# A change to a kernel

A Trainium2 kernel in raw Bass. Each change is traced through the code before it is run; then its result is given, and at the end why.

## The inputs

From the reference program:

~~~python
D_MODEL = 1024
BATCH = 1
SEQ = 256
DEPTH = 2
N_EVEN = (DEPTH + 1) // 2
N_ODD = DEPTH // 2
DN_ALPHA = (2.0 * DEPTH) ** 0.25
DN_BETA = (8.0 * DEPTH) ** -0.25
LN_EPS = 1e-5
NEG = -1e30
Q_BLOCK = 128
GM_WIDTH = D_MODEL // 2
GM_GROUPS = 4
GM_GROUP_DIM = GM_WIDTH // GM_GROUPS
GM_CHUNK = 128
MLA_HEADS = 8
MLA_NOPE = 64
MLA_ROPE = 32
MLA_V = 64
MLA_Q_RANK = D_MODEL // 4
MLA_KV_RANK = D_MODEL // 8
ROPE_BASE = 10000.0
AB_IN = 2 * GM_WIDTH + MLA_Q_RANK + MLA_KV_RANK + MLA_ROPE
AB_MIX = GM_WIDTH + MLA_HEADS * MLA_V
AB_SPLITS = (GM_WIDTH, 2 * GM_WIDTH, 2 * GM_WIDTH + MLA_Q_RANK,
             2 * GM_WIDTH + MLA_Q_RANK + MLA_KV_RANK)
NSA_HEADS = 16
NSA_GROUPS = 2
NSA_HPG = NSA_HEADS // NSA_GROUPS
NSA_DH = 64
NSA_CMP_LEN = 32
NSA_CMP_STRIDE = 16
NSA_CMP_HIDDEN = 256
NSA_SEL_LEN = 64
NSA_TOPK = 8
NSA_SEL_QBLOCK = 64
NSA_WINDOW = 512
NSA_BRANCHES = 3
NSA_KV = NSA_GROUPS * NSA_DH
C_MIX = NSA_HEADS * NSA_DH
NSA_FORCE = 1e4
MOE_GROUPS = 4
def setup_inputs(seed=0):
    out = dict(first_inputs(seed))
    for name, value in second_inputs(seed + 1).items():
        if name != "x":
            out[name + "_2"] = value
    return out
def setup_inputs(seed=0):
    import zlib
    import numpy as np
    out = dict(_drawn_inputs(seed))
    spreads = {}
    factors = {'ab_gm_ln_b': 7.038,
     'ab_mla_q_norm': 5.566,
     'ab_mla_kv_norm': 3.625,
     'c_cmp_pos': 3.972,
     'c_gate_b': 5.108,
     'moe_b_rg': 5.027,
     'moe_b_re': 5.488,
     'norm_mix_2': 7.652,
     'norm_ffn_2': 3.483,
     'attn_q_norm_2': 8.0,
     'attn_k_norm_2': 8.0,
     'moe_b_rg_2': 7.678,
     'moe_b_re_2': 6.547,
     'final_norm_2': 2.834}
    for name, (base, spread) in spreads.items():
        noise = np.random.default_rng([zlib.crc32(name.encode()), seed]).standard_normal(out[name].shape)
        drawn = base * np.exp(spread * noise) if base else spread * noise
        out[name] = __import__('jax').numpy.asarray(drawn.astype(out[name].dtype))
    for name, factor in factors.items():
        out[name] = (out[name] * factor).astype(out[name].dtype)
    return out
~~~

## The kernel

This version passes the check below. Parts that the changes do not touch are left out, as marked.

~~~python
from contextlib import ExitStack
import numpy as np
import concourse.bass as bass
from concourse import mybir
F32 = mybir.dt.float32
I32 = mybir.dt.int32
ALU = mybir.AluOpType
ACT = mybir.ActivationFunctionType
AX = mybir.AxisListType
P = 128
D = 1024
TOK = 256
TT = TOK // P
KC = D // P
NEG = -1e30
RING = 6
DEEP = 9
SLOT = 4096
FILL = 32
NG, EPG = 4, 8
NE = NG * EPG
CAP = 32
SIDE = P // CAP
ROUNDS = NE // SIDE
MAXPASS = TOK // CAP
START = 1
# ... lines 27 to 30 left out
FN1, FN2 = D // 4, D // 2
ALPHA = (2.0 * 2) ** 0.25
LN_EPS, RMS_EPS = 1e-5, 1e-6
CONSTS = 9
class Phase:
    def __init__(self, kind, layer, fn=0):
        self.kind, self.layer, self.fn = kind, layer, fn
        self.slot0 = 0
        self.moe = 0
        self.xt = 0
        self.h = 0
        self.ln = 0
# ... lines 43 to 47 left out
def run_parts(fn, i):
    if fn == FN1:
# ... lines 50 to 55 stand in the diff
def ring_places(plan):
    places = []
    last = {}
    uses = [0] * DEEP
    for ph in plan:
        if ph.kind == "moe":
            own = sorted(range(RING), key=lambda i: last.get(i, -1))
            lent = list(range(RING, DEEP))
            order = own[:4] + lent + own[4:] if ph.fn == FN1 else own[:4] + lent[:2] + own[4:] + lent[2:]
            for i in lent:
# ... lines 66 to 73 stand in the diff
    return places
def moe_slots(fn):
    return (2 * D * fn * SIDE + fn * D * SIDE) // (P * SLOT)
def build_model(nc, a, out, plan):
    at = ring_places(plan)
    with ExitStack() as ctx:
        def sb(name, shape, dt=F32):
            return ctx.enter_context(nc.sbuf_tensor(name, shape, dt))
        def sem(name):
            return ctx.enter_context(nc.semaphore(name))
        ring = sb("ring", [P, RING, SLOT])
        X = sb("X", [P, TT, D])
        XT = sb("XT", [P, KC, TOK])
        HM = sb("HM", [P, TT, D])
        gain = sb("gain", [P, D])
        shift = sb("shift", [P, D])
        mod = sb("mod", [P, 6 * D])
        mod_rows = sb("mod_rows", [P, 512])
        select = sb("select", [P, 16])
        early_rows = sb("early", [P, D])
# ... lines 94 to 96 left out
        work = sb("work", [P, 11248])
        wr = sb("wr", [P, KC, 4 + NE])
        br = sb("br", [4 + NE, 1])
        ident = sb("ident", [P, P])
        ones = sb("ones", [P, P])
        zeros = sb("zeros", [P, P])
        before = sb("before", [P, P])
# ... lines 104 to 107 left out
        stat = sb("stat", [P, 64])
# ... lines 109 to 111 left out
        acc = ctx.enter_context(nc.psum_tensor("acc", [P, TT, D], F32))
        pa = ctx.enter_context(nc.psum_tensor("pa", [P, 2, 512], F32))
        pb = ctx.enter_context(nc.psum_tensor("pb", [P, 2, 512], F32))
# ... lines 115 to 118 left out
        freed = sem("slot_freed")
        h_ready = sem("h_ready")
        xt_ps = sem("xt_ps")
        xt_ready = sem("xt_ready")
        vec = sem("vec_step")
# ... lines 124 to 129 stand in the diff
        var_ready = sem("var_ready")
        rstd_ready = sem("rstd_ready")
        mix_done = sem("mix_done")
        small = sem("small_loaded")
        result_ready = sem("result_ready")
        out_done = sem("out_done")
        phase_done = sem("phase_done")
        S = {}
# ... lines 138 to 148 left out
        def slot(q):
            i = at[q].slot
            return ring[:, i, :] if i < RING else lent[i - RING]
# ... lines 152 to 160 left out
        def bc(v, shape):
            return v.to_broadcast(shape)
# ... lines 163 to 165 left out
            def take(self, *shape, rows=P):
                n = 1
                for s in shape:
                    n *= s
                v = self.t[0:rows, self.at:self.at + n]
                self.at += n
                assert self.at <= self.t.shape[1], (self.at, self.t.shape)
                if len(shape) == 1:
                    return v
                names = " ".join(f"d{i}" for i in range(len(shape)))
                return v.rearrange(f"p ({names}) -> p {names}", **{f"d{i}": s for i, s in enumerate(shape) if i})
# ... lines 177 to 180 left out
        def by_chunk(v):
            return v[:, :, :].rearrange("p a (k c) -> p (a k) c", c=P)
        def input_wait(eng, ph, t=TT - 1):
# ... lines 184 to 188 left out
        def transpose_tensor(pe, src, ph=None):
            for t in range(TT):
                if ph:
                    input_wait(pe, ph, t)
                dst = by_chunk((pa, pb)[t])
                for k in range(KC):
                    last = nc.tensor.transpose(dst[:, k, :], src[:, t, k * P:(k + 1) * P], ident[:, :])
                last.then_inc(xt_ps, 1)
        def transpose_scalar(act, n, dst):
            act.wait_ge(xt_ps, 2 * n + 1)
            nc.scalar.copy(dst[:, :, 0:P], by_chunk(pa)).then_inc(xt_ready, 1)
        def transpose_vector(dve, n, dst):
            dve.wait_ge(xt_ps, 2 * n + 2)
            nc.vector.tensor_copy(dst[:, :, P:TOK], by_chunk(pb)).then_inc(xt_ready, 1)
        def gain_pool(pool, n, g, b=None):
# ... lines 204 to 209 left out
            pool.dma_start(shift[:, :], b.partition_broadcast(P)).then_inc(ln_loaded, 16)
        class Tally:
            def __init__(self):
                self.n = 0
# ... lines 214 to 223 stand in the diff
                pool.wait_ge(eps_added, n)
# ... lines 225 to 234 stand in the diff
        def ln_vector(dve, ph, link, mixed=False):
            dve.wait_ge(ln_loaded, 32 * (ph.ln + 1))
# ... lines 237 to 254 left out
        def mod_of(i):
            return mod[:, i * D:(i + 1) * D]
        def square_scalar(act, x, col, to=junk, ready=var_ready):
            nc.scalar.activation(to, x, ACT.Square, scale=float(D) ** -0.5, accum_out=stat[:, col:col + 1]).then_inc(squared, 1)
            act.wait_ge(squared, squares.next())
            act.sem_inc(ready, 1)
        def squares_scalar(act, first, to=junk):
            for t in range(TT):
                act.wait_ge(x_ready, first + t + 1)
                square_scalar(act, X[:, t, :], 32 + t, to)
        def scale_vector(dve, ln, link, which):
# ... lines 266 to 274 stand in the diff
                to = by_partition(to, FN2)
                halves = [(x[:, h], s[:, h], m[:, h], to[:, h]) for h in range(FN2 // FN1)]
# ... lines 277 to 283 left out
            dve.wait_ge(h_ready, h)
        def gated_vector(dve, link, which, t, n):
            link(nc.vector.tensor_tensor(HM[:, t, :], acc[:, t, :], mod_of(which)[:, :], ALU.mult))
            nc.vector.tensor_tensor(X[:, t, :], X[:, t, :], HM[:, t, :], ALU.add).then_inc(x_ready, 1)
# ... lines 288 to 294 stand in the diff
                gated_vector(dve, link, 2, t, ph.x0 + t + 1)
                modulate_vector(dve, link, 3, t, TT * (nxt.h - 1) + t + 1)
        area = Area(work)
# ... lines 298 to 314 left out
        R = [{n: sem(f"{n}{k}") for n in (
            "p_ready", "pw_ready", "rank_next", "gathered", "xg_copied", "pwt_ps", "pwt_copied", "silu_done", "hh_ready", "ht_ps", "ht_copied", "y_copied", "added")} for k in ("", "_x")]
# ... lines 317 to 437 left out
        def round_sync(sp, ph, g, wait_free, fills, slot_of, inc):
            gate, up, down = moe_names(ph)
# ... lines 440 to 442 left out
            rows = SLOT // (2 * SIDE * ph.fn)
            for i in range(n):
                dst = slot_of(i)
                wait_free(i)
                if i < n - n_down:
                    for m, w in enumerate((gate, up)):
# ... lines 449 to 451 left out
                        sp.dma_start(dst[:, m * SLOT // 2:(m + 1) * SLOT // 2].rearrange("p (j f) -> p j f", j=SIDE), src).then_inc(fills(i), inc)
                else:
                    for m in range(2):
# ... lines 455 to 461 stand in the diff
                    for k in range(KC):
                        for j in range(SIDE):
                            if k == 0 and j % 2 == 0:
                                wait_full(2 * m + j // 2)
                            at = j % 2 * RUN + k * fn
# ... lines 467 to 472 stand in the diff
                    s0 = 4 * half + 2 * m
                    for q in range(KC // 2):
                        k = half * KC // 2 + q
                        for j in range(SIDE):
                            if q == 0 and j % 2 == 0:
                                wait_full(s0 + j // 2)
                            at = j % 2 * RUN + q * fn
                            last = nc.tensor.matmul(hbank[m][j * CAP:(j + 1) * CAP, :], m_xg[:, k, j * CAP:(j + 1) * CAP],
                                                    slot_of(s0 + j // 2)[:, at:at + fn], start=(k == 0), stop=(k == KC - 1))
                    last.then_inc(free[0], 2 * free[1])
        def whole_down_tensor(pe, ph, wait_full, free, slot_of):
            n_down = ph.fn // P
            n_up = moe_slots(ph.fn) - n_down
            for c in range(n_down):
                for h in range(2):
                    for j in range(SIDE):
# ... lines 489 to 492 left out
                        last = nc.tensor.matmul(pa[j * CAP:(j + 1) * CAP, h, :], m_ht[:, c, j * CAP:(j + 1) * CAP],
# ... lines 494 to 500 stand in the diff
            n_up = moe_slots(fn) - n_down
            xg_ps = pa[:, :, :].rearrange("p a (k c) -> p (a k) c", c=P)
            hbank = (pb[:, 0, 0:fn], pb[:, 1, 0:fn])
            pe.wait_ge(r["p_ready"], t + 1 + START)
# ... lines 505 to 516 left out
            pe.wait_ge(r["pwt_copied"], t + 1 + START)
# ... lines 518 to 524 stand in the diff
                for q in range(rows):
                    k = c * rows + q
# ... lines 527 to 531 left out
            pe.wait_ge(r["hh_ready"], t + 1 + START)
            for c in range(n_down):
                hh = m_hh[:, c // 2 * FN1:(c // 2 + 1) * FN1].rearrange("p (f c) -> p f c", c=2)[:, :, c % 2]
                last = nc.tensor.transpose(pb[:, 0, c * P:(c + 1) * P], hh, ident[:, :])
# ... lines 536 to 541 stand in the diff
                held = slot_of(n_up + c).rearrange("p (j f) -> p j f", j=SIDE)
# ... lines 543 to 546 left out
                last.then_inc(*free)
            pe.wait_ge(r["y_copied"], 2 * (t + 1) + START)
            for tt in range(TT):
                for h in range(2):
# ... lines 551 to 565 stand in the diff
            shape = [P, TT, SIDE, CAP]
            dve.wait_ge(r["rank_next"], t + START)
            dve.wait_ge(r["gathered"], t + START)
            one = m_p.rearrange("p t (j s) -> p t j s", j=SIDE)
            gated = m_pw.rearrange("p t (j s) -> p t j s", j=SIDE)
            v.tensor_tensor(one, bc(iota[:, :].unsqueeze(1).unsqueeze(1), shape),
                            bc(m_rank[:, :, ex].unsqueeze(3), shape), ALU.is_equal).then_inc(r["p_ready"], 1)
            dve.wait_ge(r["p_ready"], t + 1 + START)
            dve.wait_ge(r["pwt_ps"], t + START)
            v.tensor_tensor(gated, one, bc(m_w[:, :, ex].unsqueeze(3), shape), ALU.mult).then_inc(r["pw_ready"], 1)
            v.tensor_scalar(m_rank[:, :, ex], m_rank[:, :, ex], float(CAP), None, ALU.subtract).then_inc(r["rank_next"], 1)
            dve.wait_ge(r["gathered"], t + 1 + START)
# ... lines 578 to 583 stand in the diff
            dve.wait_ge(r["ht_ps"], t + 1 + START)
            v.tensor_copy(m_ht[:, 0:fn // P, :], pb[:, 0, 0:fn].rearrange("p (c s) -> p c s", s=P)).then_inc(r["ht_copied"], 1)
            freed_all(dve)
            v.tensor_copy(m_yg[:, 4:8, :], pa[:, 1, :].rearrange("p (k c) -> p k c", c=P)).then_inc(r["y_copied"], 1)
# ... lines 588 to 605 left out
        def moe_tensor(pe, ph):
            n = moe_slots(ph.fn)
            router_tensor(pe, ph)
# ... lines 609 to 615 stand in the diff
            unit = UNITS // n
            with pe.If(more > 0):
                pe.wait_ge(R[0]["y_copied"], 2 * ROUNDS * (ph.moe + 1) + START)
# ... lines 619 to 624 left out
        def moe_other(eng, ph, body, last=False):
            n = moe_slots(ph.fn)
            up = n - ph.fn // P
# ... lines 628 to 670 left out
        MODC = 6 * D // 512
        CTXC = 2 * D // 512
# ... lines 673 to 684 stand in the diff
            done = 0
            for l in range(layer + 1):
                for m in range(n % 2, MODC if l < layer else n + 1, 2):
                    done += 32 if l == 0 and m < CTXC else 16
            return done
# ... lines 690 to 693 left out
        def w_mod_sync(sp, ph, layer):
            w = a["w_mod_2"][layer]
            for n in range(MODC):
                q = ph.slot_mod + n
                dst = slot(q).rearrange("p (k c) -> p k c", k=KC)
# ... lines 699 to 705 left out
        def between(block, ph, layer, early):
            def step(eng, i):
                n = early + i // 2
                if i % 2 and n < MODC:
                    block(eng, ph, layer, n, early)
            return step
# ... lines 712 to 729 left out
        def rows_pool(pool, layer, early):
# ... lines 731 to 733 left out
            for n in range(MODC):
                pool.wait_ge(part_copied, MODC * layer + n + 1)
                part = d_part(n, early)
# ... lines 737 to 780 stand in the diff
            for i in range(n):
                dst = slot(q0 + i)[:, 0:kk * width].rearrange("p (k c) -> p k c", k=kk)
# ... lines 783 to 785 left out
        area = Area(work)
        area.at = 6144
# ... lines 788 to 883 left out
                        v.tensor_tensor(sums, sums, sp["gate"](j), ALU.mult).then_inc(s_gated, 1)
# ... lines 885 to 891 left out
        def out_tensor(pe, ph, q0):
# ... lines 893 to 905 left out
            last.then_inc(freed, 1)
            pe.wait_ge(freed, q0 + 2)
            pe.sem_inc(mix_done, 1)
# ... lines 909 to 920 stand in the diff
        g_rope = rope[:, :].rearrange("p (t s a e) -> p t s a e", t=TT, s=2, a=2)
# ... lines 922 to 927 stand in the diff
        q_ready, qt_ps, qt_copied = sem("queries_ready"), sem("queries_t_ps"), sem("queries_t_copied")
# ... lines 929 to 947 left out
        TURN_AT = {5: 0, 6: 1}
        def second_heads(h):
            return acc[:, 0, 512:D].rearrange("p (k c) -> p k c", c=P), g_q[:, 4 * h:4 * h + 4, P:TOK]
        def gqa_sync(sp, ph):
            stream_sync(sp, a["attn_w_qkv_2"][0], ph.slot0, 4, 2, D + 2 * NKV * HD)
# ... lines 953 to 959 stand in the diff
            rows_pool(pool, 1, None)
            next_router_pool(pool, ph)
# ... lines 962 to 982 stand in the diff
                for h in range(2):
                    last = nc.tensor.matmul(acc[:, 1, h * 512:(h + 1) * 512], XT[:, k, 0:P], w_of(k)[:, h * 512:(h + 1) * 512],
# ... lines 985 to 1019 left out
                    last.then_inc(qt_ps, 1)
# ... lines 1021 to 1028 stand in the diff
            nc.scalar.copy(HM[:, 0, :], acc[:, 1, :]).then_inc(q_copied, 1)
            act.wait_ge(kt_ps, 1)
            nc.scalar.copy(g_kt[:, 0:2, :], pa[:, :, :]).then_inc(kt_copied, 1)
# ... lines 1032 to 1037 left out
            def extra(act, i):
                if i in BLOCK_AT:
                    block_scalar(act, ph, 1, BLOCK_AT[i], None)
                if i in TURN_AT:
                    turned, to = second_heads(TURN_AT[i])
                    act.wait_ge(qt_ps, 2 + TURN_AT[i])
                    nc.scalar.mul(to, turned, HD ** -0.5).then_inc(qt_copied, 1)
            att_scalar(act, ph, gqa_spec(extra))
# ... lines 1046 to 1074 stand in the diff
            link(v.tensor_reduce(stat[:, 32:48], sq, AX.X, ALU.add))
            v.tensor_scalar(stat[:, 32:48], stat[:, 32:48], 1.0 / HD, RMS_EPS, ALU.mult, ALU.add).then_inc(var_ready, 1)
# ... lines 1077 to 1128 left out
        area = Area(work)
# ... lines 1130 to 1133 left out
        f_copied = [sem(f"dft_copied{i}") for i in range(2)]
        def fourier_sync(sp, ph):
# ... lines 1136 to 1143 stand in the diff
                    pool.wait_ge(rows_moved[n % 2], rows_count(1, n))
                pool.dma_start(early_rows[:, :].rearrange("p (t n) -> p t n", t=TT), a["dft"].rearrange("(t p) n -> p t n", p=P)).then_inc(f_loaded, 16)
                gain_pool(pool, plan[ph.i + 2].ln, a["norm_mix_2"][1])
        def context_pow(pool):
            pool.wait_ge(cx_var, TT)
            cx = stat[:, 34:34 + TT]
            nc.gpsimd.tensor_scalar(cx, cx, RMS_EPS, None, ALU.add).then_inc(cx_rstd, 1)
            pool.wait_ge(cx_rstd, 1)
            nc.gpsimd.tensor_tensor(cx, cx, half[:, 0:TT], ALU.pow).then_inc(cx_rstd, 1)
# ... lines 1153 to 1155 left out
        def fourier_tensor(pe, ph):
# ... lines 1157 to 1172 left out
                                                f_a[:, 2 * g + i, s * TOK:(s + 1) * TOK], start=(i + s == 0), stop=(i + s == 2))
# ... lines 1174 to 1179 stand in the diff
                nc.scalar.copy(f_a[:, c, 0:TOK], ps[:, 0:TOK])
                nc.scalar.mul(f_a[:, c, TOK:], ps[:, TOK:], -1.0).then_inc(f_copied[1], 1)
            act.wait_ge(f_done, 1)
# ... lines 1183 to 1190 stand in the diff
                dve.wait_ge(f_ps, c + 1)
# ... lines 1192 to 1210 left out
        area = Area(work)
# ... lines 1212 to 1215 left out
        area.at = 8720
# ... lines 1217 to 1232 left out
        area = Area(work)
        area.at = 6144
# ... lines 1235 to 1456 left out
        SH, SG, SD = 16, 2, 64
        CL, CS = 32, 16
        NB = TOK // CS - CL // CS + 1
# ... lines 1460 to 1469 left out
        area = Area(work)
# ... lines 1471 to 1559 left out
            def w_of(k):
                return slot(ph.slot0 + 2 + k // 2)[:, 0:2 * C_IN].rearrange("p (k c) -> p k c", k=2)[:, k % 2, :]
# ... lines 1562 to 1753 left out
        def _(pool):
            tables_pool(pool, Link(pool, poo))
            for ph in plan:
                if ph.kind == "moe":
# ... lines 1758 to 1761 left out
                    else:
# ... lines 1763 to 1770 stand in the diff
                gain_pool(pool, last_ph.ln + 1, a["final_norm_2"])
                tile_pows(pool, RMS_EPS)
        @block.tensor
        def _(pe):
            pe.sem_inc(xfreed, CREDIT)
            for r in R:
                for s in r.values():
                    pe.sem_inc(s, START)
            for ph in plan:
# ... lines 1780 to 1787 stand in the diff
                if ph.kind == "moe":
# ... lines 1789 to 1792 left out
                    transpose_scalar(act, ph.xt, XT)
# ... lines 1794 to 1802 stand in the diff
        def _(dve):
# ... lines 1804 to 1807 left out
            for ph in plan:
# ... lines 1809 to 1820 stand in the diff
                    dict(ab=ab_vector, nsa=nsa_vector, gqa=gqa_vector, fourier=fourier_vector)[ph.kind](dve, ph, link)
                dve.sem_inc(phase_done, 1)
                if ph.i + 1 < len(plan) and ph.fn == FN1 and plan[ph.i + 1].kind == "mod":
                    dve.sem_inc(x_ready, TT)
            if final:
                dve.wait_ge(ln_loaded, 32 * (last_ph.ln + 2))
                for t in range(TT):
                    rstd_wait(dve)
                    nc.vector.scalar_tensor_tensor(X[:, t, :], X[:, t, :], stat[:, 32 + t:33 + t], gain[:, :], ALU.mult, ALU.mult).then_inc(result_ready, 1)
# ... lines 1830 to 1836 stand in the diff
        block1 = kind in ("ab", "nsa") or fn == FN1
        if not block1 and kind != "mod":
            h += 1
        ph.narrow = sum(q.fn == FN1 for q in plan)
# ... lines 1841 to 1854 stand in the diff
        ln += kind not in ("mod", "gqa")
        ph.lnh = h
        h += block1
        ph.mix = mix
# ... lines 1859 to 1861 left out
        ph.x0 = x
# ... lines 1863 to 1910 left out
~~~

## The check

Each version is built for the chip and then run in the instruction-level simulator with its race detector on. The run must end, and the outputs must be finite and agree with the reference within bounds. A version can fail by a data race, a semaphore race, a deadlock, NaN or inf, wrong values, a read of memory that it has not written, or a refusal by the build. The simulator fills memory that was never written with NaN and refuses most reads of bytes that still belong to an earlier tile. The race detector takes semaphore waits and drains, with what follows from them, as order. Queue order serves between TensorE's matmuls and transposes, except in the row-tile case below; on another engine it does not order a compute instruction's write after an earlier compute instruction's read, whatever the distance. It also counts as data races, when nothing orders them, two engines on one PSUM bank and 32-partition quadrant, reads included; two matmuls from different row tiles of one tiling mode into one bank and quadrant; and two Pool instructions in which different Q7 cores both read or both write the same 16 partitions, the cores being counted from each operand's start partition. A wait on an engine's compute instruction covers its earlier compute instructions. Most reads of SBUF or PSUM bytes last written under another tensor's name are refused, padding included.

## Change 1, to the kernel above

~~~diff
--- before.py
+++ after.py
@@ -50,6 +50,12 @@
         return [(i // 2, 2 * (i % 2), 0), (i // 2, 2 * (i % 2) + 1, 0)]
     half, w, pair = (i // 4, i // 2 % 2, i % 2) if i < 8 else ((i - 8) // 2, 2, i % 2)
     return [(w, 2 * pair, half), (w, 2 * pair + 1, half)]
+RETIRED = {1: (6, 7, 8), 2: (8,)}
+MOD_ROWS = {1: {0: (12, 13), 1: (14, 15), **{g: (2 * g - 4, 2 * g - 3) for g in range(2, 8)}},
+            2: {g: (2 * g - 2, 2 * g - 1) for g in range(1, 6)}, 3: {0: (10, 11)}}
+ROWS_BY = {"gqa": 16, "fourier": 26}
+def rows_before(moe, g):
+    return sum(len(ns) for m in MOD_ROWS for h, ns in MOD_ROWS[m].items() if (m, h) < (moe, g))
 class Place:
     def __init__(self, slot, use, after):
         self.slot, self.use, self.after = slot, use, after
@@ -66,8 +72,9 @@
                 last.pop(i, None)
         else:
             order = sorted(range(RING), key=lambda i: last.get(i, -1))
+        rest = [i for i in order if i not in RETIRED.get(ph.moe, ())] if ph.kind == "moe" else order
         for n in range(ph.slots()):
-            i = order[n % len(order)]
+            i = order[n] if n < len(order) else rest[(n - len(order)) % len(rest)]
             uses[i] += 1
             places.append(Place(i, uses[i], last.get(i)))
             last[i] = len(places) - 1
@@ -124,6 +131,7 @@
         eps_added = sem("eps_added")
         squared = sem("squared")
         x_ready = sem("x_ready")
+        tile_squares = sem("tile_squares")
         poo = sem("pool_step")
         ln_loaded = sem("ln_loaded")
         ln_used = sem("ln_used")
@@ -214,10 +222,13 @@
             def next(self):
                 self.n += 1
                 return self.n
-        served, awaited, squares = Tally(), Tally(), Tally()
-        def pow_pool(pool, cols, eps=None):
+        served, awaited, squares, varied = Tally(), Tally(), Tally(), Tally()
+        def pow_pool(pool, cols, eps=None, own=None):
             n = served.next()
-            pool.wait_ge(var_ready, n)
+            if own is None:
+                pool.wait_ge(var_ready, varied.next())
+            else:
+                pool.wait_ge(tile_squares, own)
             x = stat[:, cols]
             if eps is not None:
                 nc.gpsimd.tensor_scalar(x, x, eps, None, ALU.add).then_inc(eps_added, 1)
@@ -225,10 +236,8 @@
             else:
                 pool.sem_inc(eps_added, 1)
             nc.gpsimd.tensor_tensor(x, x, half[:, 0:cols.stop - cols.start], ALU.pow).then_inc(rstd_ready, 1)
-        def tile_pows(pool, eps, between=None):
-            for t in range(TT):
-                if t and between:
-                    between(pool)
+        def tile_pows(pool, eps):
+            for t in range(TT):
                 pow_pool(pool, slice(32 + t, 33 + t), eps)
         def rstd_wait(dve):
             dve.wait_ge(rstd_ready, awaited.next())
@@ -266,9 +275,14 @@
             dve.wait_ge(ln_loaded, 32 * (ln + 1))
             link(nc.vector.scalar_tensor_tensor(shift[:, :], mod_of(which + 1), 1.0, gain[:, :], ALU.add, ALU.mult))
             dve.sem_inc(ln_used, 1)
+        def scaled_vector(dve, ln, link, n):
+            dve.wait_ge(row_copied, n)
+            dve.wait_ge(ln_loaded, 32 * (ln + 1))
+            link(nc.vector.scalar_tensor_tensor(mod_of(1), mod_of(1), 1.0, gain[:, :], ALU.add, ALU.mult))
+            dve.sem_inc(ln_used, 1)
         def modulate_vector(dve, link, which, t, h):
             v = nc.vector
-            x, s, m, to = X[:, t, :], shift[:, :], mod_of(which), HM[:, t, :]
+            x, s, m, to = X[:, t, :], shift[:, :] if which == 3 else mod_of(1), mod_of(which), HM[:, t, :]
             halves = [(x, s, m, to)]
             if which == 3:
                 x, s, m = (z.rearrange("p (h f r) -> p h f r", h=FN2 // FN1, f=P) for z in (x, s, m))
@@ -288,7 +302,7 @@
             dve.wait_ge(x_ready, n)
         def mixed_vector(dve, ph, link):
             nxt = plan[ph.i + 1]
-            dve.wait_ge(row_copied, ph.rows0)
+            dve.wait_ge(row_copied, ROWS_BY[ph.kind])
             scale_vector(dve, nxt.ln, link, 3)
             for t in range(TT):
                 dve.wait_ge(mix_done, TT * ph.mix + t + 1)
@@ -455,7 +469,7 @@
                         c = i - (n - n_down)
                         src = down[bass.ds(g * SIDE + m * 2, 2)].rearrange("j (h p c) f -> h c p j f", p=P, c=2)[c // 2, c % 2]
                         sp.dma_start(dst[:, m * SLOT // 2:(m + 1) * SLOT // 2].rearrange("p (j f) -> p j f", j=2), src).then_inc(fills(i), inc)
-        def whole_up_tensor(pe, ph, wait_full, free, slot_of, hbank):
+        def whole_up_tensor(pe, ph, g, wait_full, free, slot_of, hbank):
             fn = ph.fn
             if fn == FN1:
                 for m in range(2):
@@ -467,6 +481,8 @@
                             last = nc.tensor.matmul(hbank[m][j * CAP:(j + 1) * CAP, :], m_xg[:, k, j * CAP:(j + 1) * CAP],
                                                     slot_of(2 * m + j // 2)[:, at:at + fn], start=(k == 0), stop=(k == KC - 1))
                     last.then_inc(free[0], 2 * free[1])
+                    if m == 0:
+                        context_tensor(pe, ph, g)
                 return
             for half in range(2):
                 for m in range(2):
@@ -494,7 +510,7 @@
                                                 slot_of(i)[:, at:at + 512], start=(c == 0), stop=(c == n_down - 1))
                 if c % 2:
                     last.then_inc(free[0], 2 * free[1])
-        def round_tensor(pe, ph, r, t, wait_full, free, slot_of, whole=False):
+        def round_tensor(pe, ph, r, t, wait_full, free, slot_of, whole=False, g=None):
             fn = ph.fn
             rows = SLOT // (2 * SIDE * fn)
             n_down = fn // P
@@ -518,7 +534,8 @@
             pe.wait_ge(r["ht_copied"], t + START)
             pe.wait_ge(r["xg_copied"], 2 * (t + 1) + START)
             if whole:
-                whole_up_tensor(pe, ph, wait_full, free, slot_of, hbank)
+                rows_tensor(pe, ph, g)
+                whole_up_tensor(pe, ph, g, wait_full, free, slot_of, hbank)
             for c in range(0 if whole else n_up):
                 wait_full(c)
                 held = slot_of(c).rearrange("p (m j r f) -> p m j r f", m=2, j=SIDE, r=rows)
@@ -536,6 +553,8 @@
             last.then_inc(r["ht_ps"], 1)
             pe.wait_ge(r["ht_copied"], t + 1 + START)
             if whole:
+                rows_done(pe, ph, g)
+                context_done(pe, ph, g)
                 whole_down_tensor(pe, ph, wait_full, free, slot_of)
             for c in range(0 if whole else n_down):
                 wait_full(n_up + c)
@@ -551,15 +570,19 @@
                     last = nc.tensor.matmul(acc[:, tt, h * 512:(h + 1) * 512], m_pwt[:, tt * P:(tt + 1) * P],
                                             m_yg[:, 4 * h:4 * h + 4, :], start=False, stop=True, skip_group_check=True)
             last.then_inc(r["added"], 1)
-        def round_scalar(act, ph, r, t, freed_gate, freed_all):
+        def round_scalar(act, ph, r, t, g, freed_gate, freed_all):
             fn = ph.fn
             act.wait_ge(r["gathered"], t + 1 + START)
             nc.scalar.copy(m_xg[:, 0:4, :], pa[:, 0, :].rearrange("p (k c) -> p k c", c=P)).then_inc(r["xg_copied"], 1)
+            if r is R[0]:
+                rows_scalar(act, ph, g)
             freed_gate(act)
             nc.scalar.activation(m_silu[:, 0:fn], pb[:, 0, 0:fn], ACT.Silu).then_inc(r["silu_done"], 1)
+            if r is R[0]:
+                context_scalar(act, ph, g)
             freed_all(act)
             nc.scalar.copy(m_yg[:, 0:4, :], pa[:, 0, :].rearrange("p (k c) -> p k c", c=P)).then_inc(r["y_copied"], 1)
-        def round_vector(dve, ph, r, t, g, freed_up, freed_all):
+        def round_vector(dve, ph, link, r, t, g, freed_up, freed_all):
             fn = ph.fn
             v = nc.vector
             ex = bass.ds(g * SIDE, SIDE)
@@ -578,6 +601,8 @@
             v.tensor_copy(m_xg[:, 4:8, :], pa[:, 1, :].rearrange("p (k c) -> p k c", c=P)).then_inc(r["xg_copied"], 1)
             dve.wait_ge(r["pwt_ps"], t + 1 + START)
             v.tensor_copy(m_pwt, pb[:, 1, 0:TOK]).then_inc(r["pwt_copied"], 1)
+            if r is R[0]:
+                rows_vector(dve, ph, link, g)
             dve.wait_ge(r["silu_done"], t + 1 + START)
             freed_up(dve)
             v.tensor_tensor(m_hh[:, 0:fn], m_silu[:, 0:fn], pb[:, 1, 0:fn], ALU.mult).then_inc(r["hh_ready"], 1)
@@ -609,7 +634,7 @@
             for g in range(ROUNDS):
                 q = ph.slot0 + g * n
                 round_tensor(pe, ph, R[0], g + ROUNDS * ph.moe, lambda i: slot_wait(pe, q + i), (freed, 1),
-                             lambda i: slot(q + i), whole=True)
+                             lambda i: slot(q + i), whole=True, g=g)
             pe.wait_ge(extra_ready, ph.moe + 1)
             more = pe.value_load(extra_i[0:1, ph.moe, 0:1], min_val=0, max_val=MAXPASS - 1)
             base = pe.value_load(extra_i[0:1, ph.moe, 1:2], min_val=0, max_val=4 * (MAXPASS - 1))
@@ -673,12 +698,10 @@
         area = Area(work)
         area.at = 8208
         d_cond = area.take(KC, CAP)
-        d_sel = work[:, 6144:6144 + (MODC + CTXC) * P].rearrange("p (n c) -> p n c", c=P)
-        c_mod = work[:, 9200:9200 + 2 * D]
+        c_mod = mod[:, 4 * D:6 * D]
         d_bank = acc[:, 0, 512:D]
         cond_ready, cond_silu = sem("cond_ready"), sem("cond_silu")
-        part_copied, row_ps, row_copied, sel_ready = sem("part_copied"), sem("row_ps"), sem("row_copied"), sem("selectors_ready")
-        work_free = sem("work_free")
+        part_copied, row_ps, row_copied = sem("part_copied"), sem("row_ps"), sem("row_copied")
         bias_loaded = sem("bias_loaded")
         rows_moved = [sem(f"rows_moved{i}") for i in range(2)]
         def rows_count(layer, n):
@@ -737,44 +760,73 @@
                 pool.dma_start(mod_rows[4 * n:4 * n + 4, :], part[0:P:CAP, :]).then_inc(rows_moved[n % 2], 16)
                 if layer == 0 and n < CTXC:
                     pool.dma_start(mod_rows[48 + 4 * n:52 + 4 * n, :], part[1:P:CAP, :]).then_inc(rows_moved[n % 2], 16)
-        N_SHIFT_SCALE = 4
-        def mod_blocks(ph):
-            return [*range(N_SHIFT_SCALE), *(range(MODC, MODC + CTXC) if ph.layer == 0 else ()), *range(N_SHIFT_SCALE, MODC)]
-        def mod_bank(i):
-            return (pa, pb)[i // 2 % 2][:, i % 2, :]
-        def mod_tensor(pe, ph):
-            pe.wait_ge(bias_loaded, 16 * (ph.layer + 1))
-            for n in (MODC - 2, MODC - 1):
-                pe.wait_ge(rows_moved[n % 2], rows_count(ph.layer, n))
-            blocks = mod_blocks(ph)
+        flat_xt = XT[:, 0:4, :].rearrange("p k c -> p (k c)")
+        def rows_tensor(pe, ph, g):
+            blocks = MOD_ROWS.get(ph.moe, {}).get(g, ())
+            if blocks:
+                layer = int(ph.moe > 1)
+                pe.wait_ge(bias_loaded, 16 * (layer + 1))
+                for n in (MODC - 2, MODC - 1):
+                    pe.wait_ge(rows_moved[n % 2], rows_count(layer, n))
             for i, n in enumerate(blocks):
-                if i == 0 or i == N_SHIFT_SCALE:
-                    pe.wait_ge(sel_ready, 2 * ph.layer + 1 + (i > 0))
-                if i >= 4:
-                    pe.wait_ge(row_copied, ph.rows0 + i - 3)
-                nc.tensor.matmul(mod_bank(i), d_sel[:, n, :], mod_rows[:, :], start=True, stop=True).then_inc(row_ps, 1)
-            pe.wait_ge(row_copied, ph.rows0 + len(blocks))
-        flat_xt = XT[:, 0:4, :].rearrange("p k c -> p (k c)")
-        ctx_in = mod[:, 4 * D:6 * D].rearrange("p (t d) -> p t d", t=TT)
-        def mod_scalar(act, ph):
-            act.wait_ge(work_free, ph.layer + 1)
-            for lo, hi in ((0, N_SHIFT_SCALE), (N_SHIFT_SCALE, MODC + CTXC)):
-                nc.scalar.copy(d_sel[:, lo:hi, :], bc(select[:, lo:hi].unsqueeze(2), [P, hi - lo, P])).then_inc(sel_ready, 1)
-            if ph.layer == 0:
+                nc.tensor.matmul(pa[:, i, :], bc(select[:, n:n + 1], [P, P]), mod_rows[:, :], start=True, stop=True).then_inc(row_ps, 1)
+        def rows_done(pe, ph, g):
+            if g in MOD_ROWS.get(ph.moe, {}):
+                pe.wait_ge(row_copied, rows_before(ph.moe, g) + 2)
+        def rows_scalar(act, ph, g):
+            blocks = MOD_ROWS.get(ph.moe, {}).get(g, ())
+            if (ph.moe, g) == (1, 2):
+                act.wait_ge(freed, ph.slot0 + 7)
+            if (ph.moe, g) == (1, 6):
+                act.wait_ge(cx_ready, 1)
+            if (ph.moe, g) == (2, 1):
+                act.wait_ge(freed, ph.slot0 + DEEP)
+            for i, n in enumerate(blocks):
+                act.wait_ge(row_ps, rows_before(ph.moe, g) + i + 1)
+                dst = mod[:, n * 512:(n + 1) * 512] if n < MODC else c_mod[:, (n - MODC) * 512:(n - MODC + 1) * 512]
+                nc.scalar.copy(dst, pa[:, i, :]).then_inc(row_copied, 1)
+            if (ph.moe, g) == (1, 2):
                 act.wait_ge(cx_loaded, 16)
                 for t in range(TT):
-                    square_scalar(act, ctx_in[:, t, :], 34 + t, flat_xt, cx_var)
+                    square_scalar(act, g_cx[:, t, :], 34 + t, work[:, 9200:9200 + D], cx_var)
+            if (ph.moe, g) == (1, 3):
                 act.wait_ge(cx_rstd, 2)
                 for t in range(TT):
-                    nc.scalar.mul(g_cx[:, t, :], ctx_in[:, t, :], stat[:, 34 + t:35 + t]).then_inc(cx_normed, 1)
-            for i, n in enumerate(mod_blocks(ph)):
-                if ph.layer == 1 and i == N_SHIFT_SCALE:
-                    squares_scalar(act, ph.x0 - TT, flat_xt)
-                act.wait_ge(row_ps, ph.rows0 + i + 1)
-                dst = mod[:, n * 512:(n + 1) * 512] if n < MODC else c_mod[:, (n - MODC) * 512:(n - MODC + 1) * 512]
-                nc.scalar.copy(dst, mod_bank(i)).then_inc(row_copied, 1)
-            if ph.layer == 0:
-                squares_scalar(act, ph.x0 - TT, flat_xt)
+                    nc.scalar.mul(g_cx[:, t, :], g_cx[:, t, :], stat[:, 34 + t:35 + t]).then_inc(cx_normed, 1)
+        def rows_vector(dve, ph, link, g):
+            v = nc.vector
+            if (ph.moe, g) == (1, 2):
+                dve.wait_ge(small, ph.small)
+                dve.wait_ge(row_copied, 4)
+                link(v.scalar_tensor_tensor(c_mod[:, D:], c_mod[:, D:], 1.0, early_rows[:, :], ALU.add, ALU.mult))
+            if (ph.moe, g) == (1, 4):
+                dve.wait_ge(row_copied, 8)
+                link(v.scalar_tensor_tensor(mod_of(1), mod_of(1), 1.0, early_rows[:, :], ALU.add, ALU.mult))
+            if ph.moe == 1 and g in (4, 5):
+                t = g - 4
+                dve.wait_ge(cx_normed, TT)
+                link(v.tensor_tensor(g_cx[:, t, :], g_cx[:, t, :], c_mod[:, D:], ALU.mult))
+                link(v.tensor_tensor(g_cx[:, t, :], g_cx[:, t, :], c_mod[:, 0:D], ALU.add))
+                if t == TT - 1:
+                    dve.sem_inc(cx_ready, 1)
+            if (ph.moe, g) == (2, 3):
+                scaled_vector(dve, plan[ph.i + 2].ln, link, rows_before(2, 3))
+        def context_tensor(pe, ph, g):
+            if ph.moe == 1 and g >= ROUNDS - TT:
+                t = g - (ROUNDS - TT)
+                pe.wait_ge(cx_ready, 1)
+                rows_done(pe, ph, g)
+                for k in range(KC):
+                    last = nc.tensor.transpose(by_chunk(pa)[:, k, :], g_cx[:, t, k * P:(k + 1) * P], ident[:, :])
+                last.then_inc(cx_ps, 1)
+        def context_done(pe, ph, g):
+            if ph.moe == 1 and g >= ROUNDS - TT:
+                pe.wait_ge(cx_copied, g - (ROUNDS - TT) + 1)
+        def context_scalar(act, ph, g):
+            if ph.moe == 1 and g >= ROUNDS - TT:
+                t = g - (ROUNDS - TT)
+                act.wait_ge(cx_ps, t + 1)
+                nc.scalar.copy(g_hct[:, :, t * P:(t + 1) * P], by_chunk(pa)).then_inc(cx_copied, 1)
         def weights_of(w, cols, kk, i):
             return w[i * kk * P:(i + 1) * kk * P, cols].rearrange("(k p) c -> p k c", p=P)
         def stream_sync(sp, w, q0, n, kk, width):
@@ -909,12 +961,12 @@
         NH, HD, NKV = 16, 64, 4
         NKEY = 2 * TOK
         area = Area(work)
-        g_cx = area.take(TT, D)
-        g_k = work[:, 0:2048].rearrange("p (t j u e) -> p t j u e", t=4, j=NKV, u=2)
+        g_k = area.take(4, NKV, 2, HD)
+        g_v = area.take(4, NKV * HD)
         g_hct = area.take(KC, TOK)
         g_q = g_hct
-        g_v = area.take(4, NKV * HD)
         g_tmp = area.take(D)
+        g_cx = area.take(TT, D)
         area.at = 8480
         g_root = area.take(48)
         g_turn = area.take(TT, 2, 2, 2, HD // 2)
@@ -922,6 +974,7 @@
         g_kt = work[:, 9200:11248].rearrange("p (j t) -> p j t", j=NKV)
         cx_loaded, cx_var, cx_rstd, cx_normed = sem("context_loaded"), sem("context_squares"), sem("context_rstd"), sem("context_normed")
         cx_ready, q_copied = sem("context_ready"), sem("q_copied")
+        cx_ps, cx_copied, cx_kv = sem("context_t_ps"), sem("context_t_copied"), sem("context_keys_copied")
         g_sq = [shift[:, :], t_e[:, 0, :]]
         kv_done, q_done, q_squared = sem("keys_values_done"), sem("queries_done"), sem("queries_squared")
         k_ready, kt_ps, kt_copied = sem("keys_ready"), sem("keys_t_ps"), sem("keys_t_copied")
@@ -953,7 +1006,8 @@
             w_mod_sync(sp, ph, 1)
             stream_sync(sp, a["attn_w_o_2"][0], ph.slot_mod + MODC, 2, 4, D)
         def gqa_pool(pool, ph):
-            tile_pows(pool, RMS_EPS)
+            for t in range(TT):
+                pow_pool(pool, slice(32 + t, 33 + t), RMS_EPS, t + 1)
             pow_pool(pool, slice(32, 48))
             for t in range(TT):
                 pow_pool(pool, slice(16 * t, 16 * t + 16))
@@ -962,21 +1016,20 @@
         def gqa_tensor(pe, ph):
             def w_of(k):
                 return slot(ph.slot0 + k // 2)[:, 0:3072].rearrange("p (k c) -> p k c", k=2)[:, k % 2, :]
-            transpose_tensor(pe, HM, ph)
-            pe.wait_ge(xt_ready, 2 * (ph.xt + 1))
+            pe.wait_ge(R[0]["y_copied"], 2 * ROUNDS * 2 + START)
             for k in range(KC):
                 if k % 2 == 0:
                     slot_wait(pe, ph.slot0 + k // 2)
                 for t in range(TT):
-                    last = nc.tensor.matmul(acc[:, 0, t * 512:(t + 1) * 512], XT[:, k, t * P:(t + 1) * P], w_of(k)[:, D:D + 512],
+                    last = nc.tensor.matmul(pa[:, t, :], g_hct[:, k, t * P:(t + 1) * P], w_of(k)[:, D:D + 512],
                                             start=(k == 0), stop=(k == KC - 1))
             last.then_inc(kv_done, 1)
-            pe.wait_ge(cx_ready, 1)
-            transpose_tensor(pe, g_cx)
-            pe.wait_ge(xt_ready, 2 * (ph.xt + 2))
+            pe.wait_ge(cx_kv, 2 * TT)
+            transpose_tensor(pe, HM, ph)
+            pe.wait_ge(xt_ready, 2 * (ph.xt + 1))
             for k in range(KC):
                 for t in range(TT):
-                    last = nc.tensor.matmul(pa[:, t, :], g_hct[:, k, t * P:(t + 1) * P], w_of(k)[:, D:D + 512],
+                    last = nc.tensor.matmul(acc[:, 0, t * 512:(t + 1) * 512], XT[:, k, t * P:(t + 1) * P], w_of(k)[:, D:D + 512],
                                             start=(k == 0), stop=(k == KC - 1))
             last.then_inc(kv_done, 1)
             for k in range(KC):
@@ -1021,8 +1074,15 @@
             att_tensor(pe, ph, gqa_spec(extra))
             out_tensor(pe, ph, ph.slot_mod + MODC)
         def gqa_scalar(act, ph):
+            moe = plan[ph.i - 2]
+            for t in range(TT):
+                act.wait_ge(h_ready, TT * moe.lnh + t + 1)
+                square_scalar(act, X[:, t, :], 32 + t, flat_xt, tile_squares)
+            act.wait_ge(kv_done, 1)
+            for t in range(TT):
+                nc.scalar.copy(g_k[:, 2 + t, :, 0, :], pa[:, t, 0:256].rearrange("p (j e) -> p j e", j=NKV)).then_inc(cx_kv, 1)
+                nc.scalar.copy(g_v[:, 2 + t, :], pa[:, t, 256:512]).then_inc(cx_kv, 1)
             transpose_scalar(act, ph.xt, XT)
-            transpose_scalar(act, ph.xt + 1, g_hct)
             cond_scalar(act, ph, 1)
             act.wait_ge(q_done, 1)
             nc.scalar.activation(g_sq[0], acc[:, 1, :], ACT.Square).then_inc(q_squared, 1)
@@ -1046,29 +1106,20 @@
         def gqa_vector(dve, ph, link):
             v = nc.vector
             cond_vector(dve, 1)
-            dve.wait_ge(small, ph.small)
-            dve.wait_ge(row_copied, ph.rows0 - MODC + N_SHIFT_SCALE)
-            link(v.scalar_tensor_tensor(shift[:, :], mod_of(1), 1.0, early_rows[:, :], ALU.add, ALU.mult))
-            link(v.scalar_tensor_tensor(c_mod[:, D:], c_mod[:, D:], 1.0, early_rows[:, :], ALU.add, ALU.mult))
             for t in range(TT):
                 modulate_vector(dve, link, 0, t, TT * (ph.h - 1) + t + 1)
             transpose_vector(dve, ph.xt, XT)
-            dve.wait_ge(cx_normed, TT)
-            for t in range(TT):
-                link(v.tensor_tensor(g_cx[:, t, :], g_cx[:, t, :], c_mod[:, D:], ALU.mult))
-                link(v.tensor_tensor(g_cx[:, t, :], g_cx[:, t, :], c_mod[:, 0:D], ALU.add))
-            dve.sem_inc(cx_ready, 1)
-            transpose_vector(dve, ph.xt + 1, g_hct)
             for w in range(2):
                 for c in range(2):
                     for u in range(2):
                         g = hgain[:, w, :].rearrange("p (a u e) -> p a u e", a=2, u=2)[:, :, u, :]
                         link(v.tensor_tensor(g_turn[:, :, w, c, u, :].rearrange("p t (a e) -> p t a e", a=2), g_rope[:, :, c, :, :],
                                              bc(g.unsqueeze(1), [P, TT, 2, 16]), ALU.mult))
-            for i, bank in enumerate((acc[:, 0, :].rearrange("p (t c) -> p t c", t=TT), pa)):
-                dve.wait_ge(kv_done, i + 1)
-                link(v.tensor_copy(g_k[:, 2 * i:2 * i + 2, :, 0, :], bank[:, :, 0:256].rearrange("p t (j e) -> p t j e", j=NKV)))
-                link(v.tensor_copy(g_v[:, 2 * i:2 * i + 2, :], bank[:, :, 256:512]))
+            own = acc[:, 0, :].rearrange("p (t c) -> p t c", t=TT)
+            dve.wait_ge(kv_done, 2)
+            link(v.tensor_copy(g_k[:, 0:2, :, 0, :], own[:, :, 0:256].rearrange("p t (j e) -> p t j e", j=NKV)))
+            link(v.tensor_copy(g_v[:, 0:2, :], own[:, :, 256:512]))
+            dve.wait_ge(cx_kv, 2 * TT)
             keys = work[:, 0:2048].rearrange("p (n u e) -> p n u e", u=2, e=HD)[:, :, 0, :]
             sq = g_tmp.rearrange("p (h e) -> p h e", e=HD)
             link(v.tensor_tensor(sq, keys, keys, ALU.mult))
@@ -1136,8 +1187,8 @@
             stream_sync(sp, a["fourier_w_o_2"][0], ph.slot0, 2, 4, D)
         def ahead_pool(pool, ph):
             if plan[ph.i + 1].layer == 0:
-                pool.wait_ge(phase_done, ph.i)
-                pool.dma_start(ctx_in, a["ctx_2"][0].rearrange("(t p) d -> p t d", p=P)).then_inc(cx_loaded, 16)
+                pool.wait_ge(freed, ph.slot0 + 6)
+                pool.dma_start(g_cx, a["ctx_2"][0].rearrange("(t p) d -> p t d", p=P)).then_inc(cx_loaded, 16)
             else:
                 pool.wait_ge(cx_ready, 1)
                 for n in (MODC - 2, MODC - 1):
@@ -1174,6 +1225,7 @@
             last.then_inc(f_done, 1)
             out_tensor(pe, ph, ph.slot0)
         def fourier_scalar(act, ph):
+            squares_scalar(act, ph.x0 - TT, flat_xt)
             for c in range(1, KC, 2):
                 act.wait_ge(f_ps, c + 1)
                 ps = (pa, pb)[c // 2 % 2][:, c % 2, :]
@@ -1183,8 +1235,6 @@
             nc.scalar.copy(XT[:, 0:4, :], acc[:, 0, :].rearrange("p (k c) -> p k c", c=TOK)).then_inc(s_out, 1)
         def fourier_vector(dve, ph, link):
             v = nc.vector
-            dve.wait_ge(row_copied, ph.rows0 - MODC + N_SHIFT_SCALE)
-            scale_vector(dve, ph.ln, link, 0)
             for t in range(TT):
                 modulate_vector(dve, link, 0, t, TT * (ph.h - 1) + t + 1)
             for c in range(0, KC, 2):
@@ -1763,8 +1813,9 @@
                         gain_pool(pool, ph.ln, a["norm_ffn_2"][ph.layer])
                     if ph.i + 1 < len(plan) and plan[ph.i + 1].kind == "mod":
                         ahead_pool(pool, ph)
-                    before_gqa = ph.fn == FN1 and ph.i + 1 < len(plan) and plan[ph.i + 1].kind == "mod"
-                    tile_pows(pool, None if ph.fn == FN1 else RMS_EPS, context_pow if before_gqa else None)
+                    if ph.moe == 1:
+                        context_pow(pool)
+                    tile_pows(pool, None if ph.fn == FN1 else RMS_EPS)
                 elif ph.kind != "mod":
                     dict(ab=ab_pool, nsa=nsa_pool, gqa=gqa_pool, fourier=fourier_pool)[ph.kind](pool, ph)
             if final:
@@ -1780,8 +1831,8 @@
                 if ph.kind == "moe":
                     transpose_tensor(pe, source(ph), ph)
                     moe_tensor(pe, ph)
-                else:
-                    dict(ab=ab_tensor, nsa=nsa_tensor, mod=mod_tensor, gqa=gqa_tensor, fourier=fourier_tensor)[ph.kind](pe, ph)
+                elif ph.kind != "mod":
+                    dict(ab=ab_tensor, nsa=nsa_tensor, gqa=gqa_tensor, fourier=fourier_tensor)[ph.kind](pe, ph)
         @block.scalar
         def _(act):
             for ph in plan:
@@ -1794,9 +1845,9 @@
                     if ph.fn == FN1:
                         by_run_scalar(act, ph, 1)
                     router_scalar(act, ph)
-                    moe_other(act, ph, lambda r, t, g, gate, up, every: round_scalar(act, ph, r, t, gate, every))
-                else:
-                    dict(ab=ab_scalar, nsa=nsa_scalar, mod=mod_scalar, gqa=gqa_scalar, fourier=fourier_scalar)[ph.kind](act, ph)
+                    moe_other(act, ph, lambda r, t, g, gate, up, every: round_scalar(act, ph, r, t, g, gate, every))
+                elif ph.kind != "mod":
+                    dict(ab=ab_scalar, nsa=nsa_scalar, gqa=gqa_scalar, fourier=fourier_scalar)[ph.kind](act, ph)
             if final:
                 squares_scalar(act, last_ph.x0)
         @block.vector
@@ -1809,12 +1860,11 @@
                 if ph.kind == "moe":
                     transpose_vector(dve, ph.xt, XT)
                     router_vector(dve, ph, link)
-                    moe_other(dve, ph, lambda r, t, g, gate, up, every: round_vector(dve, ph, r, t, g, up, every), last=True)
-                    if ph.i + 1 < len(plan) and plan[ph.i + 1].kind == "mod":
-                        dve.sem_inc(work_free, 1)
+                    moe_other(dve, ph, lambda r, t, g, gate, up, every: round_vector(dve, ph, link, r, t, g, up, every), last=True)
                     if ph.fn == FN1:
                         ln_vector(dve, ph, link)
                     else:
+                        dve.wait_ge(row_copied, rows_before(ph.moe + (ph.moe == 3), 0))
                         for t in range(TT):
                             gated_vector(dve, link, 5, t, ph.x0 + t + 1)
                 elif ph.kind != "mod":
@@ -1830,7 +1880,7 @@
 def make_plan(kinds):
     plan = []
     slot = 0
-    moe = xt = h = ln = small = att = out_ = masked = rows = mix = x = 0
+    moe = xt = h = ln = small = att = out_ = masked = mix = x = 0
     for i, (kind, layer, fn) in enumerate(kinds):
         ph = Phase(kind, layer, fn)
         ph.i = i
@@ -1841,14 +1891,12 @@
         ph.slot0, ph.moe, ph.xt, ph.h, ph.ln, ph.att0, ph.out0, ph.masked0 = slot, moe, xt, h, ln, att, out_, masked
         ph.natt = {"ab": 4, "nsa": 16, "gqa": 16}.get(kind, 0)
         ph.slot_mod = slot + {"nsa": 6, "gqa": 4}.get(kind, 0)
-        ph.rows0 = rows
-        rows += {0: 16, 1: 12}[layer] if kind == "mod" else 0
         ph.nout = {"ab": 5, "nsa": 8, "gqa": 8, "fourier": 2}.get(kind, 0)
         small += 16 * {"ab": 0, "nsa": 9, "moe": 0, "gqa": 0, "fourier": 0, "mod": 0}[kind]
         ph.small = small
         slot += ph.slots()
         moe += kind == "moe"
-        xt += {"mod": 0, "fourier": 0, "gqa": 2}.get(kind, 1)
+        xt += {"mod": 0, "fourier": 0, "gqa": 1}.get(kind, 1)
         att += ph.natt
         out_ += ph.nout
         masked += ph.natt if kind in ("ab", "nsa") else 0
~~~

### Trace

1. The hunks, in order.
   - `RETIRED`, `MOD_ROWS`, `ROWS_BY`, `rows_before`: row blocks per round.
   - `ring_places`: from n = 9 on, retired lent slots are skipped.
   - `tile_squares`, the `varied` tally, `own` in `pow_pool`; `tile_pows` loses `between`.
   - `scaled_vector` scales `mod_of(1)` in place; `modulate_vector` reads it when `which` is 0; `mixed_vector` waits 16 or 26.
   - Round functions gain row and context hooks, on `pa`, `mod`, `row_ps`, `row_copied`.
   - `d_sel`, `sel_ready` and `work_free` go; `c_mod` moves to `mod[:, 4D:6D]`.
   - The mod phase bodies become `rows_*` and `context_*`.
   - The `work` layout of gqa changes; new `cx_ps`, `cx_copied`, `cx_kv`.
   - gqa projects the context first, from `g_hct` into `pa`, and squares on `tile_squares`.
   - Fourier squares move into `fourier_scalar`; its scale moves into moe 2.
   - Dispatch, `make_plan`: no mod body, `rows0` gone, gqa takes one `xt`.

2. Row counts. In moe 1, g=0 is (12,13), g=1 is (14,15), and g=2..7 are (0,1) to (10,11), 16 in all. Moe 2 gives (0,1) to (8,9) at g=1..5, reaching 26. Moe 3 gives (10,11), reaching 28. `ROWS_BY` is 16 and 26. The wait at the end of moe 2 is `rows_before(2, 0)` = 16; at moe 3 it is `rows_before(4, 0)` = 28. `scaled_vector` at (2,3) waits 20, when blocks 2,3 (`mod_of(1)`) are copied. At (1,2) the wait of 4 covers 14,15; at (1,4) the wait of 8 covers 2,3. Every count matches its data.

3. Does a row copy destroy a live modulation row? In moe 1, `c_mod` is columns 4096 to 6144. Blocks 8,9 overwrite its first half at g=6, after `act.wait_ge(cx_ready, 1)`; 10,11 follow at g=7. `cx_ready` rises at g=5 after both linked adds. In moe 2, blocks 0 to 9 cover columns 0 to 5120, while `gated_vector(dve, link, 5, ...)` reads 5120 to 6144, still layer 0. Layer 1's 10,11 come only in moe 3. Closed.

4. Slots. With FN1 a round has 6 slots: (2·1024·256·4 + 256·1024·4)/524288. The moe 1 order puts 6,7,8 at n=4,5,6; n=7,8 take the last two own slots, and n=9 onward uses the six own slots. So the lent ones are used once. The context load waits `freed >= slot0+6`, the end of round 0, covering slots 6 and 7. ACT at (1,2) waits slot0+7, covering slot 8; round 1 raises `freed` to slot0+12, so it is met. With FN2 a round has 12; slot 8 is n=8, and (2,1) waits slot0+9, met by the end of round 0. The `lent` views are in omitted lines; the waits fit slots 6,7 in `work` and slot 8 in `mod`, and this stays an inference. The storage of the extra passes is omitted too.

5. `pa` inside a round. PE passes `xg_copied` at `2*(t+1)+START`, so both gather copies have read `pa`. Row matmuls then fill banks 0 and 1 with `start=True`; ACT copies each after `row_ps`. `rows_done` waits before `whole_down_tensor` writes `pa`. At g=6,7 `context_tensor` calls `rows_done` first, transposes into all of `pa`, and `context_done` waits `cx_copied` 1 then 2. The up matmuls write `pb` only. No PSUM overlap remains.

6. Could the new order deadlock? Round 6 on ACT: `cx_ready`, row copies, gate, Silu, `cx_ps`. PE sends row matmuls, m=0, the `freed` increment, transposes, m=1. The gate wait is met at m=0, before the transposes; `rows_done` needs copies that come before the gate. DVE raised `cx_ready` in round 5, needing `cx_normed` from ACT round 3, which needs Pool's `cx_rstd`. Pool reaches `context_pow` after `ahead_pool`, needing only `freed` and ACT's round 2 squares. It then serves `tile_pows` for the layer norm after the rounds. In moe 2 the fourier gain load follows gqa's `ln_used`, so (2,3) is served. No cycle.

7. The stationary operand is `bc(select[:, n:n+1], [P, P])`: partitions come from dim 0, with a zero free step. It is an SBUF read, with the values `d_sel` held as copies. The Trainium skill's SBUF page requires dim 0 to step one row and leaves later dims as element steps, which this meets. n runs to 15 in a 16-column `select`.

8. `work` layout: `g_k` 0–2048, `g_v` 2048–3072, `g_hct` 3072–5120, `g_tmp` 5120–6144, `g_cx` 6144–8192. `d_cond` at 8208 and the square scratch at 9200–10224 are clear of them. `g_hct` is written at rounds 6,7 while the rounds still use their own tiles. Is it clear of them? The tile offsets are omitted; two lent slots of 4096 ending at 11248 would start at 3056, below 3072, but that is not printed. `g_cx` is scaled and modulated in place, behind `cx_rstd` and `cx_normed`.

9. gqa start. PE waits `y_copied` 2·8·2+START, follows the extra passes in program order, then writes `pa`. ACT copies after `kv_done` 1: four `cx_kv` increments, with waits for 2·TT = 4 on PE and DVE. `transpose_tensor` then reuses `pa`. Do ACT's writes to `g_k`, `g_v` collide with round reads? ACT has also waited `h_ready` from the layer norm, after all DVE round work, and PE's reads precede `kv_done`. Own keys go to `acc` after `xt_ready`, which follows the norm's read of `acc`. `xt` counts one transpose.

10. Squares. Old ACT squares and DVE variances both raised `var_ready`. Now ACT may square tile 0 while DVE still does tile 1, and `tile_squares` separates them. `pow_pool` advances `varied` only without `own`, while `served` still advances for `eps_added`. The read of `X` waits `TT * moe.lnh + t + 1`, with `plan[ph.i - 2]` the moe before mod. That this marks the final write of `X` rests on the omitted body of `ln_vector`. The statistic at column 32+t was read by DVE before that signal.

11. `XT` as scratch: ACT's squares precede Pool's power, then modulation, then the transposes that refill `XT`. In fourier the squares wait `x_ready`, after moe 2. `early_rows` is replaced after `cx_ready`, behind both its reads. The old `small` wait moved to (1,2), with the same total.

12. No fault is established. The riskiest access is ACT's write of `g_hct` during rounds 6,7, next to live round tiles and retired slots; the retirement in `ring_places` with the wait on slot0+7 closes the slot side. The omitted tile offsets and extra-pass storage leave doubt. Forecast: it passes.

Verdict before the run: it passes the check (chance of passing: 77 in 100).

### Result

The version passed the check. It also gave the right result on a Trainium2 chip.

## Why change 1 passed

A near version failed with a data race:

~~~text
RaceCondition: Single-core race (core 0)
WRITE(stat) without proper synchronization with prior op WRITE(stat) which is Pool instruction #86, but this WRITE is only synchronized with Pool instructions through #85.
Prior Instruction I-1472 :  PL TensorTensor out=[dt.float32@stat_set+33:[[64, 128], [1, 1]]] in=[dt.float32@stat_set+33:[[64, 128], [1, 1]], dt.float32@half_set:[[64, 128], [1, 1]]] op=AluOpType.pow  update:S[rstd_ready]++1
[cut]
~~~

From that version to this one:

~~~diff
--- before.py
+++ after.py
@@ -132,4 +132,5 @@
         squared = sem("squared")
         x_ready = sem("x_ready")
+        tile_squares = sem("tile_squares")
         poo = sem("pool_step")
         ln_loaded = sem("ln_loaded")
@@ -222,8 +223,11 @@
                 self.n += 1
                 return self.n
-        served, awaited, squares = Tally(), Tally(), Tally()
-        def pow_pool(pool, cols, eps=None):
+        served, awaited, squares, varied = Tally(), Tally(), Tally(), Tally()
+        def pow_pool(pool, cols, eps=None, own=None):
             n = served.next()
-            pool.wait_ge(var_ready, n)
+            if own is None:
+                pool.wait_ge(var_ready, varied.next())
+            else:
+                pool.wait_ge(tile_squares, own)
             x = stat[:, cols]
             if eps is not None:
@@ -1003,5 +1007,6 @@
             stream_sync(sp, a["attn_w_o_2"][0], ph.slot_mod + MODC, 2, 4, D)
         def gqa_pool(pool, ph):
-            tile_pows(pool, RMS_EPS)
+            for t in range(TT):
+                pow_pool(pool, slice(32 + t, 33 + t), RMS_EPS, t + 1)
             pow_pool(pool, slice(32, 48))
             for t in range(TT):
@@ -1073,5 +1078,5 @@
             for t in range(TT):
                 act.wait_ge(h_ready, TT * moe.lnh + t + 1)
-                square_scalar(act, X[:, t, :], 32 + t, flat_xt)
+                square_scalar(act, X[:, t, :], 32 + t, flat_xt, tile_squares)
             act.wait_ge(kv_done, 1)
             for t in range(TT):
~~~

The change lets ACT square tile 0 as soon as `act.wait_ge(h_ready, TT * moe.lnh + t + 1)` passes for it, while DVE may still be in the layer norm of tile 1. Both producers serve Pool through column 32+t of `stat`. Giving the squares their own semaphore, `square_scalar(act, X[:, t, :], 32 + t, flat_xt, tile_squares)`, with `pool.wait_ge(tile_squares, own)`, keeps the two streams apart.

In the near version both raised `var_ready`, and Pool waited on a bare total. ACT's increment for tile 0 could stand in for DVE's variance of tile 1, so Pool's power on column 33 could start early. The message names that power, Pool #86 on `stat_set+33`, against a WRITE ordered only through #85. The second instruction is cut; likely it is DVE's write of tile 1's variance, ordered after tile 0's power alone.

Before the change, the squares waited for `x_ready`, raised by `dve.sem_inc(x_ready, TT)` after the whole norm, so one count sufficed.

The deciding rule follows from the code's counting waits: where one producer's increment can meet a wait meant for the other producer, a total does not tell which producer raised it. The message supplies one side of the resulting unordered pair, Pool's power on column 33; the other side is cut and known only as a WRITE to `stat`. The version passed the simulator and, separately, gave the right result on a Trainium2 chip.

The trace in hindsight. Step 10 decided it: it saw ACT squaring tile 0 while DVE still does tile 1 and named `tile_squares` as the separator.

Step 12 placed the greatest risk at `g_hct`; the near run broke at `stat`.

Step 10 leaned on the omitted body of `ln_vector`. Steps 4 and 8 leaned on the omitted `lent` views and round tile offsets, which step 8 partly guessed, and step 4 left the extra passes' storage open. The pass shows no conflict at those places for the tested input; it does not show the omitted offsets themselves.

To carry over. When a change lets a second engine raise a counting semaphore earlier than before, check whether its increment can meet a wait meant for the other producer; where it can, separate the counts or order the producers.
